# A change to a kernel

A Trainium2 kernel in Tile. Each change is traced through the code before it is run; then its result is given, and at the end why.

## The inputs

From the reference program:

~~~python
D_MODEL = 1024
BATCH = 1
SEQ = 128
DEPTH = 2
DEC_BATCH = 1
DEC_SEQ = 512
PAST_LEN = 128
GRID_W = 64
N_EVEN = (DEPTH + 1) // 2
N_ODD = DEPTH // 2
N_SUB = 3
HEAD_DIM = 64
N_RET = 8
RET_DK = 64
RET_DV = 64
RET_CHUNK = 128
RET_GN_EPS = 1e-5
N_Q = 8
N_KV = 2
Q_GROUP = N_Q // N_KV
Q_BLOCK = 128
ROPE_THETA = 10000.0
N_NA = 16
NA_KR_MAX = 8
NA_KC = 16
D_FF = 2816
EPS = 1e-6
RET_W = N_RET * RET_DK
RET_VW = N_RET * RET_DV
GQA_W = N_Q * HEAD_DIM
KV_W = N_KV * HEAD_DIM
AB_IN = 2 * RET_W + 2 * RET_VW + GQA_W + 2 * KV_W
AB_SPLITS = (RET_W, 2 * RET_W, 2 * RET_W + RET_VW, 2 * RET_W + 2 * RET_VW,
             2 * RET_W + 2 * RET_VW + GQA_W, 2 * RET_W + 2 * RET_VW + GQA_W + KV_W)
AB_OUT = RET_VW + GQA_W
NA_W = N_NA * HEAD_DIM
kernel_name = 'hybrid_flow_retention_gqa_natten'
_drawn_inputs = setup_inputs
def setup_inputs(seed: int = 0) -> dict:
    key = jax.random.key(seed)
    ks = jax.random.split(key, 26)
    def nrm(i, shape, scale):
        return jax.random.normal(ks[i], shape, jnp.float32) * scale
    D = D_MODEL
    decay_logit = jnp.log(2.0 ** (5.0 + jnp.arange(N_RET, dtype=jnp.float32)) - 1.0)
    return {
        'x_prompt': nrm(0, (BATCH, SEQ, D), 1.0),
        'x_sample': nrm(1, (DEC_BATCH, DEC_SEQ, D), 1.0),
        'cache_gqa_k': nrm(2, (DEC_BATCH, N_EVEN, PAST_LEN, N_KV, HEAD_DIM), 1.0),
        'cache_gqa_v': nrm(3, (DEC_BATCH, N_EVEN, PAST_LEN, N_KV, HEAD_DIM), 1.0),
        'state_ret_fwd': nrm(4, (DEC_BATCH, N_EVEN, N_RET, RET_DK, RET_DV), 0.5),
        'state_ret_bwd': nrm(5, (DEC_BATCH, N_EVEN, N_RET, RET_DK, RET_DV), 0.5),
        'cache_na_k': nrm(6, (DEC_BATCH, N_ODD, PAST_LEN, N_NA, HEAD_DIM), 1.0),
        'cache_na_v': nrm(7, (DEC_BATCH, N_ODD, PAST_LEN, N_NA, HEAD_DIM), 1.0),
        'c': nrm(8, (DEC_BATCH, D), 1.0),
        'c_ctx': nrm(9, (D,), 1.0),
        'mod_w': nrm(10, (DEPTH, D, 3 * N_SUB * D), 0.5 * D ** -0.5),
        'mod_b': nrm(11, (DEPTH, 3 * N_SUB * D), 0.02),
        'norm_pre': 1.0 + nrm(12, (DEPTH, N_SUB, D), 0.02),
        'norm_post': 1.0 + nrm(13, (DEPTH, N_SUB, D), 0.02),
        'ffn_w_in': nrm(14, (DEPTH, 2, D, 2 * D_FF), D ** -0.5),
        'ffn_w_out': nrm(15, (DEPTH, 2, D_FF, D), D_FF ** -0.5),
        'ab_w_in': nrm(16, (N_EVEN, D, AB_IN), D ** -0.5),
        'ab_w_out': nrm(17, (N_EVEN, AB_OUT, D), AB_OUT ** -0.5),
        'ret_decay_fwd': decay_logit[None, :] + nrm(18, (N_EVEN, N_RET), 0.1),
        'ret_decay_bwd': decay_logit[None, :] + nrm(19, (N_EVEN, N_RET), 0.1),
        'ret_gn': 1.0 + nrm(20, (N_EVEN, RET_VW), 0.02),
        'gqa_q_norm': 1.0 + nrm(21, (N_EVEN, HEAD_DIM), 0.02),
        'gqa_k_norm': 1.0 + nrm(22, (N_EVEN, HEAD_DIM), 0.02),
        'na_w_qkv': nrm(23, (N_ODD, D, 3 * NA_W), D ** -0.5),
        'na_w_out': nrm(24, (N_ODD, NA_W, D), NA_W ** -0.5),
        'na_rpb': nrm(25, (N_ODD, N_NA, 2 * NA_KR_MAX - 1, 2 * NA_KC - 1), 0.1),
    }
def setup_inputs(seed=0):
    import zlib
    import numpy as np
    out = dict(_drawn_inputs(seed))
    spreads = {}
    factors = {'cache_gqa_k': 5.477,
     'cache_gqa_v': 4.189,
     'norm_post': 5.704,
     'ret_gn': 8.0,
     'gqa_q_norm': 8.0,
     'gqa_k_norm': 3.494,
     'na_rpb': 5.276}
    for name, (base, spread) in spreads.items():
        noise = np.random.default_rng([zlib.crc32(name.encode()), seed]).standard_normal(out[name].shape)
        drawn = base * np.exp(spread * noise) if base else spread * noise
        out[name] = __import__('jax').numpy.asarray(drawn.astype(out[name].dtype))
    for name, factor in factors.items():
        out[name] = (out[name] * factor).astype(out[name].dtype)
    return out
~~~

## The kernel

This version passes the check below. Parts that the changes do not touch are left out, as marked.

~~~python
import itertools
from contextlib import ExitStack
import concourse.bass as bass
import concourse.tile as tile
from concourse import mybir
from concourse._compat import with_exitstack
F32 = mybir.dt.float32
F32R = mybir.dt.float32r
BF16 = mybir.dt.bfloat16
AF = mybir.ActivationFunctionType
ALU = mybir.AluOpType
AX = mybir.AxisListType
D = 1024
NK = D // 128
NT = 5
TOK = NT * 128
SAMPLE, PROMPT = 0, 1
D_FF = 2816
N_FF = D_FF // 128
PARTS = (2, 4, 4, 4, 4, 4)
EPS = 1e-6
W_BUFS = 5
# ... lines 23 to 28 stand in the diff
        self.nc, self.raw_pool, self.w_pool, self.specs = nc, raw_pool, w_pool, specs
        self.raws, self.ready = [], []
        self.n_dma = self.n_split = self.n_get = self.n_done = 0
        self.late, self.extra = late, {}
        self.limit = W_BUFS
    def load(self):
        if self.n_dma == len(self.specs):
            return
        k, n, srcs = self.specs[self.n_dma][1]
        raw = self.raw_pool.tile([128, 1024], F32, tag="raw", name="raw", bufs=RAW_BUFS)
        view = raw[:, :k * n].rearrange("p (k n) -> p k n", k=k)
        for p0, np_, c0, src in srcs:
            self.nc.sync.dma_start(out=view[p0:p0 + np_, :, c0:c0 + src.shape[-1]], in_=src)
        self.raws.append(raw)
        self.n_dma += 1
    def _room(self):
# ... lines 45 to 47 left out
        if key in self.late:
            return key in self.extra
        held = [k for k, _ in self.specs[self.n_done:self.n_split] if k not in self.late]
        return len(held) < self.limit
    def pump(self):
        while self.n_dma < min(len(self.specs), self.n_split + RAW_BUFS):
            self.load()
        while self._room():
            self.split()
            self.load()
    def split(self):
        key, (k, n, _) = self.specs[self.n_split]
        raw = self.raws.pop(0)
        if key in self.late:
            hi, lo = self.extra.pop(key)()
        else:
            hi = self.w_pool.tile([128, 1024], F32R, tag="whi", name="whi", bufs=W_BUFS)
            lo = self.w_pool.tile([128, 1024], F32R, tag="wlo", name="wlo", bufs=W_BUFS)
        self.nc.scalar.copy(hi[:, :k * n], raw[:, :k * n])
        self.nc.vector.tensor_tensor(
            out=lo[:, :k * n], in0=raw[:, :k * n], in1=hi[:, :k * n].bitcast(F32), op=ALU.subtract
        )
        self.ready.append(
            (hi[:, :k * n].rearrange("p (k n) -> p k n", k=k), lo[:, :k * n].rearrange("p (k n) -> p k n", k=k))
        )
        self.n_split += 1
    def get(self, key):
        assert self.specs[self.n_get][0] == key, (self.specs[self.n_get][0], key)
        self.n_get += 1
        return self.ready.pop(0)
# ... lines 78 to 80 left out
PASSES = ((0, 0), (0, 1), (1, 0))
GROUPS = ((0, 384), (384, 256))
def whole(src):
    return src.shape[1], src.shape[2], [(0, 128, 0, src)]
def kblock(w, k0, nk, c0, n):
    return w[k0 * 128:(k0 + nk) * 128, c0:c0 + n].rearrange("(k p) n -> p k n", p=128)
def merge(a, b, idle=None):
    ta, tb = sum(c for c, _ in a), sum(c for c, _ in b)
    qa, qb = [g for _, g in a], [g for _, g in b]
    da = db = 0.0
    while qa or qb:
        use_a = qa and (not qb or da * tb <= db * ta)
        q = qa if use_a else qb
        cost = next(q[0], None)
        if idle and not qa:
            idle()
        if cost is None:
            q.pop(0)
        elif use_a:
            da += cost
        else:
            db += cost
@with_exitstack
def hybrid_flow_kernel(ctx: ExitStack, tc: tile.TileContext, I, O, subs=None):
    nc = tc.nc
    subs = subs or [(l, s) for l in range(2) for s in range(3)]
    const = ctx.enter_context(tc.tile_pool(name="const", bufs=1))
    state = ctx.enter_context(tc.tile_pool(name="state", bufs=1))
    dram = ctx.enter_context(tc.tile_pool(name="dram", bufs=1, space=bass.MemoryType.DRAM))
    wpool = ctx.enter_context(tc.tile_pool(name="w", bufs=1))
    tokp = ctx.enter_context(tc.tile_pool(name="tok", bufs=2))
    small = ctx.enter_context(tc.tile_pool(name="small", bufs=4))
    cur = {}
    def bank(shape=(128, 512), dtype=F32):
        return cur["ps"].tile(list(shape), dtype, tag="ps", name="ps")
    def psum_pool():
        return tc.tile_pool(name="psum", bufs=8, space=bass.MemoryType.PSUM, reuse_waits="tile")
    def big(tag, shape, dtype=F32):
        return tokp.tile(list(shape), dtype, tag=tag, name=tag)
    specs = []
    def ffn_parts():
        f0, out = 0, []
        for n in PARTS:
            out.append(list(range(f0, f0 + n)))
            f0 += n
        return out
    late = set()
    def ffn_specs(l, j):
        wi, wo = I["ffn_w_in"][l, j], I["ffn_w_out"][l, j]
        first = not specs
        if first:
            for q in range(NK // 2):
                srcs = [(0, 128, 256 * u, kblock(wi, 2 * q, 2, u * D_FF, 256)) for u in range(2)]
                specs.append((("first", q), (2, 512, srcs)))
        for p, fts in enumerate(ffn_parts()):
            for f in fts if p or not first else ():
                for u in range(2):
                    specs.append((("in", l, j, f, u), whole(kblock(wi, 0, 8, u * D_FF + f * 128, 128))))
            if p < len(PARTS) - 1:
                for h in range(2):
                    for f in fts[::2]:
                        specs.append((("out", l, j, f, h), whole(kblock(wo, f, 2, h * 512, 512))))
            else:
                for f in fts:
                    specs.append((("out", l, j, f), whole(kblock(wo, f, 1, 0, 1024))))
                late.update(("out", l, j, f) for f in fts[-2:])
    AB_COLS = {"q": 0, "k": 512, "v": 1024, "g": 1536}
    def ab_specs():
        w, wo = I["ab_w_in"][0], I["ab_w_out"][0]
        for j in range(5):
            if j < 4:
                for n in "qkvg":
                    specs.append((("ab", n, j), whole(kblock(w, 0, 8, AB_COLS[n] + 128 * j, 128))))
            if j > 0:
                for n in GQA_BESIDE[j - 1]:
                    c0 = {"k": 2560, "v": 2688}.get(n)
                    specs.append((("gqa", n), whole(kblock(w, 0, 8, 2048 + 128 * n if c0 is None else c0, 128))))
        for k in (0, 2):
            for h in range(2):
                specs.append((("mo", 0, k, h), whole(kblock(wo, k, 2, h * 512, 512))))
        for j in (0, 2):
            for h in range(2):
                srcs = []
                for g in range(2):
                    r0 = 512 + 256 * g + 64 * j
                    src = wo[r0:r0 + 128, h * 512:(h + 1) * 512].rearrange("(k p) n -> p k n", p=64)
                    srcs.append((64 * g, 64, 0, src))
                specs.append((("mo", 0, 4 + j, h), (2, 512, srcs)))
        late.update(("mo", 0, k, h) for k, h in OUT_LATE)
    def na_specs():
        w, wo = I["na_w_qkv"][0], I["na_w_out"][0]
        for j in range(8):
            for n in range(3):
                specs.append((("na", n, j), whole(kblock(w, 0, 8, 1024 * n + 128 * j, 128))))
        for k in range(0, NK, 2):
            for h in range(2):
                specs.append((("mo", 1, k, h), whole(kblock(wo, k, 2, h * 512, 512))))
        late.update(("mo", 1, k, h) for k, h in OUT_LATE)
# ... lines 179 to 183 left out
    ident = const.tile([128, 128], F32, name="ident")
# ... lines 185 to 199 left out
    hT = [state.tile([128, NK, TOK], F32R, name=f"hT{i}") for i in range(2)]
    modrows = [[dram.tile([2, D], F32, name=f"mod{l}_{r}") for r in range(9)] for l in range(2)]
    nc.scalar.activation(out=cc, in_=craw, func=AF.Silu)
    def split(src, hi, lo):
        a = nc.scalar.copy(hi, src)
        return a, nc.vector.tensor_tensor(out=lo, in0=src, in1=hi.bitcast(F32), op=ALU.subtract)
# ... lines 206 to 210 left out
    def mod_gen(pool, todo):
        N, NQ = 512, 4
        units = [(l, r, h, q) for l, r in todo for h in range(D // N) for q in range(NQ)]
        raws, late = {}, []
        def load(i):
            if i < len(units):
                l, r, h, q = units[i]
                raw = pool.tile([128, 2, N], F32, tag="mraw", name="mraw", bufs=2)
# ... lines 219 to 221 left out
        for i, (l, r, h, q) in enumerate(units):
            load(i + 1)
            raw = raws.pop(i)
# ... lines 225 to 238 left out
            if q == NQ - 1:
                row = pool.tile([128, 256], F32, tag="mrow1", name="mrow1", bufs=2)
                c0 = r * D + h * N
# ... lines 242 to 248 left out
                def reduce(acc=acc, l=l, r=r, h=h, row=row):
# ... lines 250 to 258 left out
                    for c in range(2):
                        dst = modrows[l][r][c, h * N:(h + 1) * N].rearrange("(e n) -> e n", e=2)
# ... lines 261 to 295 left out
        for m, (src, c0, n) in zip(ms, pieces):
# ... lines 297 to 305 left out
    def post_norm(t, pieces, G, last=False):
        yg = big("tok", [128, D])
        r = rstd(pieces)
        for i, (src, c0, n) in enumerate(pieces):
            eng = nc.vector if src.space == bass.MemoryType.PSUM or (last and i) else nc.gpsimd
            eng.tensor_tensor(out=yg[:, c0:c0 + n], in0=src, in1=G[cond_of(t)][:, c0:c0 + n], op=ALU.mult)
        for c0, n in [(c0, n) for _, c0, n in pieces] if last else [(0, D)]:
# ... lines 313 to 321 left out
        ps = [bank([128, 4, 128]) for _ in range(2)]
# ... lines 323 to 338 left out
    def tail(emit, pieces, G, nxt, m, mid=None):
# ... lines 340 to 348 left out
        def turn(t):
            if nxt is not None:
                return to_feature(t, xn[t], m)
# ... lines 352 to 366 left out
    def finish(t):
        dst = O["y_sample"][0, t * 128:(t + 1) * 128, :] if t < 4 else O["y_prompt"][0]
# ... lines 369 to 391 left out
    def ffn(fp, l, s, pending, side, nxt, banks0=None):
# ... lines 393 to 395 left out
        G = m = None
# ... lines 397 to 412 left out
        for p, fts in enumerate(parts):
# ... lines 414 to 459 left out
            if p == 2:
                G = load_gate(l, s, 0.5)
# ... lines 462 to 472 left out
            if not last:
                for h in range(2):
                    ws = [stream.get(("out", l, j, f, h)) for f in fts[::2]]
                    for tiles in ((0, 1, 2), (3, 4)):
# ... lines 477 to 483 left out
                        for t in tiles:
                            dst = yacc[t][:, h * 512:(h + 1) * 512]
# ... lines 486 to 489 left out
            else:
# ... lines 491 to 504 left out
                def emit(t):
                    acc = [bank() for _ in range(2)]
                    cols = [slice(h * 512, (h + 1) * 512) for h in range(2)]
# ... lines 508 to 517 left out
                    for h in range(2):
                        dst = yacc[t][:, cols[h]]
# ... lines 520 to 525 left out
    def start(sp, l, s):
# ... lines 527 to 534 left out
        def load(ct):
            for kk in range(2):
                raw = raws[ct, kk] = sp.tile([128, 4, 2, 128], F32, tag="raw", name="raw", bufs=8)
# ... lines 538 to 553 left out
        for t in range(NT):
            xn = pre_norm(t)
            for half in range(2):
                ps = bank([128, 4, 128])
                for k in range(4):
                    c0 = (4 * half + k) * 128
                    nc.tensor.transpose(ps[:, k, :], xn[:, c0:c0 + 128], ident)
                dst = xnT[:, 4 * half:4 * half + 4, t * 128:(t + 1) * 128]
# ... lines 562 to 659 left out
    def evac(banks, dst, scale=None):
# ... lines 661 to 665 left out
    def evac_f32(banks, dst, func=AF.Copy):
        for grp, (o, n) in enumerate(GROUPS):
            nc.scalar.activation(out=dst[:, o:o + n], in_=banks[grp], func=func)
    def mixer_ab(mp, mctx, pending, nxt):
        rctx, gctx = ExitStack(), ExitStack()
        rp = rctx.enter_context(tc.tile_pool(name="ret", bufs=1, reuse_waits="tile"))
        xctx = ExitStack()
        xp = xctx.enter_context(tc.tile_pool(name="retx", bufs=1, side="right", reuse_waits="tile"))
        def mt(shape=(128, TOK), dtype=F32):
            return mp.tile(list(shape), dtype, tag="m", name="m", bufs=10)
        def rt(shape=(128, TOK), dtype=F32):
            return rp.tile(list(shape), dtype, tag="r", name="r", bufs=6)
        def wt(tag, shape, dtype=F32):
            return wpool.tile(list(shape), dtype, tag=tag, name=tag, bufs=W_BUFS)
# ... lines 680 to 715 left out
        jobs, after = [], []
# ... lines 717 to 725 left out
        def project(j, banks=None):
            out = {}
            def steps():
                bs = banks
                for half, names in enumerate(("qk", "vg")):
# ... lines 731 to 736 left out
                    if half == 0:
# ... lines 738 to 740 left out
                        kp = out["kp"] = rp.tile([128, 128], F32, tag="kp", name="kp", bufs=2)
# ... lines 742 to 759 left out
        def retain(j, pr):
            def scores(hh, jt):
                qk, r = pr["qk"], slice(64 * hh, 64 * hh + 64)
                ps = bank()
                for n, (a, b) in enumerate(PASSES):
                    nc.tensor.matmul(
                        out=ps, lhsT=qk[r, 2 + a, jt * 128:(jt + 1) * 128], rhs=qk[r, b, 0:512],
                        start=(n == 0), stop=(n == 2),
                    )
                st = wt("wlo", [128, 512])
                nc.vector.tensor_tensor(
                    out=st, in0=ps, in1=tab[hh][:, 384 - 128 * jt:896 - 128 * jt], op=ALU.mult
                )
                S = wt("whi", [128, 2, 512], F32R)
                split(st, S[:, 0, :], S[:, 1, :])
                return S
# ... lines 776 to 801 left out
            def steps():
# ... lines 803 to 806 left out
                v2 = big("tok", [128, NT, 2, 128], F32R)
                pa, pb = bank([128, 4, 128]), bank([128, 1, 128])
# ... lines 809 to 819 left out
                items = [(hh, jt) for hh in range(2) for jt in range(4)]
# ... lines 821 to 833 left out
                nc.tensor.transpose(pk, pr["kp"], ident)
# ... lines 835 to 895 left out
        def group_norm(j, o, gate):
# ... lines 897 to 911 left out
            def back():
                pa, pb = spare_bank([128, 4, 128]), spare_bank([128, 128])
# ... lines 914 to 924 left out
        def token_major(gT):
            pa, pb = bank([128, 4, 128]), bank([128, 128])
# ... lines 927 to 929 left out
        def heads_in(n, gT):
# ... lines 931 to 934 left out
            def turn():
                pa, pb = token_major(gT)
                nc.scalar.copy(gt[:, 0:4].rearrange("p t h d -> p (t h d)"), pa)
                nc.scalar.copy(gt[:, 4].rearrange("p h d -> p (h d)"), pb)
# ... lines 939 to 952 left out
            def rope():
                t2 = tmp[:, 1, 0:512].rearrange("p (t h d) -> p t h d", t=4, h=2)
                for hh in range(2):
                    src = gt[:, 0:4, hh, :].rearrange("p t (a b e) -> p t a b e", a=2, b=2)
                    dst = t2[:, :, hh, :].rearrange("p t (a b e) -> p t a b e", a=2, b=2)
# ... lines 958 to 964 left out
            return [turn, norm, wait, scale, rope]
        def values_in(vT):
            def load():
                nc.sync.dma_start(out=v[:, 5, :], in_=I["cache_gqa_v"][0, 0].rearrange("s h d -> s (h d)"))
            def turn():
                pa, pb = token_major(vT)
                nc.scalar.copy(v[:, 0:4, :], pa)
                nc.scalar.copy(v[:, 4, :], pb)
                nc.sync.dma_start(out=O["new_gqa_v"][0, 0].rearrange("s h d -> s (h d)"), in_=v[:, 4, :])
            return [load, turn]
        def keys_in(gt):
            cache = mt([128, 1, 2, 64])
# ... lines 977 to 991 left out
            def turn(key, part, h, last):
                blk = st[key, part].rearrange("p b u d -> p b (u d)")
                n = blk.shape[1] // 2
                for i in range(0, n, 4):
                    m = min(4, n - i)
                    ps = bank([128, 4, 128], F32R)
                    for t in range(m):
                        nc.tensor.transpose(ps[:, t, :], blk[:, 2 * (i + t) + h, :], ident_r)
                    src = ps[:, 0:m, :].rearrange("p t d -> p (t d)").bitcast(F32)
                    if key == "c":
                        dst = kT2[:, part, h, 512:640]
                    elif i == 4:
                        dst = kPT[:, part, h, :]
                    else:
                        dst = kT2[:, part, h, 0:512]
                    if h:
                        nc.vector.tensor_copy(dst, src)
                    else:
                        nc.scalar.copy(dst, src)
                if last:
                    st.pop((key, part))
# ... lines 1013 to 1021 left out
        def queries_in(j):
# ... lines 1023 to 1027 left out
            def turn(hh):
                if hh == 0 and j % 2 == 0:
                    for i in range(2):
                        qT[2 * j + i] = mt(dtype=F32R)
                ps = spare_bank([128, 4, 128], F32R)
                for t in range(4):
                    nc.tensor.transpose(ps[:, t, :], stk[:, t, hh, :], ident_r)
                dst, src = qT[2 * j + hh][:, 0:512], ps.rearrange("p t d -> p (t d)").bitcast(F32)
                if hh:
                    nc.vector.tensor_copy(dst, src)
                else:
                    nc.scalar.copy(dst, src)
# ... lines 1040 to 1066 left out
        pr, gen = project(0, banks)
# ... lines 1068 to 1074 left out
        for j in range(4):
# ... lines 1076 to 1084 left out
            if j < 3:
                nx, gen = project(j + 1)
                beside.insert(0, (26100, gen))
            merge(beside, [(22000, retain(j, pr))], job)
            pr = nx
# ... lines 1090 to 1092 left out
        gp = gctx.enter_context(tc.tile_pool(name="gqa", bufs=1, reuse_waits="tile"))
        for h in (2, 3, 6, 7):
            qT[h] = gp.tile([128, TOK], F32R, tag="q", name="q", bufs=4)
        jobs += after + queries_in(1) + queries_in(3)
        for j in range(4):
            jobs.append(lambda j=j: split(yr[j], hT[0][:, j, :], hT[1][:, j, :]))
# ... lines 1099 to 1101 left out
        with tc.tile_pool(name="psa", bufs=2, space=bass.MemoryType.PSUM, reuse_waits="tile") as pp:
            def pt_bank(shape=(128, 4, 128), dtype=F32):
                return pp.tile(list(shape), dtype, tag="pt", name="pt", bufs=3)
            spare_bank = pt_bank
            ptag = [0]
            def pt_tile():
                ptag[0] ^= 1
                return big(("tok", "xn")[ptag[0]], [128, 512])
            def scores(h, t, total):
                ps = pp.tile([128, 2, 512], F32, tag="sc", name="sc", bufs=2)
                q = qT[h][:, t * 128:(t + 1) * 128]
                for c in range(2):
                    for p in range(2):
                        nc.tensor.matmul(
                            out=ps[:, c, 0:320], lhsT=q, rhs=kT2[:, p, h // 4, c * 320:(c + 1) * 320],
                            start=(p == 0), stop=(p == 1),
                        )
                nb = small.tile([128, 1], F32, tag="nb", name="nb")
                nc.vector.tensor_reduce(out=nb, in_=ps[:, :, 0:320], axis=AX.XY, op=ALU.max)
                nc.vector.tensor_scalar(out=nb, in0=nb, scalar1=-0.125, scalar2=None, op0=ALU.mult)
                n = next(count) % 10
                P = gp.tile([128, 2, 320], F32, tag="P", name="P", bufs=6) if n < 6 else mt([128, 2, 320])
                nc.scalar.activation(out=P, in_=ps[:, :, 0:320], func=AF.Exp, scale=0.125, bias=nb, accum_out=total)
                return P.rearrange("p a b -> p (a b)")
            def turn(Ps, kt):
                ps = pt_bank()
                for i in range(4):
                    nc.tensor.transpose(ps[:, i, :], Ps[i][:, kt * 128:(kt + 1) * 128], ident)
                PT = pt_tile()
                if kt % 2:
                    nc.scalar.copy(PT, ps.rearrange("p i q -> p (i q)"))
                else:
                    nc.vector.tensor_copy(PT, ps.rearrange("p i q -> p (i q)"))
                return PT
            def weigh(acc, PT, kt):
                for g in range(2):
                    nc.tensor.matmul(
                        out=acc[64 * g:64 * g + 64, :], lhsT=v[:, kt if kt < 4 else 5, 64 * g:64 * g + 64],
                        rhs=PT[:, 256 * g:256 * g + 256], start=(kt == 0), stop=(kt == 4),
                    )
            def prompt():
                Ps = []
                for g in range(2):
                    ps = pp.tile([128, 4, 128], F32, tag="sc", name="sc", bufs=2)
# ... lines 1146 to 1153 left out
                    P = mt([128, 4, 128])
                    nc.vector.tensor_reduce(out=nb, in_=ps, axis=AX.X, op=ALU.max)
                    nc.vector.tensor_scalar(out=nb, in0=nb, scalar1=-0.125, scalar2=None, op0=ALU.mult)
                    for i in range(4):
                        nc.scalar.activation(
                            out=P[:, i, :], in_=ps[:, i, :], func=AF.Exp, scale=0.125, bias=nb[:, i], accum_out=sm[:, i]
                        )
                    nc.vector.reciprocal(out=sm, in_=sm)
                    nc.vector.tensor_tensor(out=P, in0=P, in1=sm.to_broadcast([128, 4, 128]), op=ALU.mult)
                    Ps.append(P)
                yield
                PT = []
                for g in range(2):
                    ps = pt_bank()
                    for i in range(4):
                        nc.tensor.transpose(ps[:, i, :], Ps[g][:, i, :], ident)
                    PT.append(pt_tile())
                    (nc.vector.tensor_copy if g else nc.scalar.copy)(PT[g], ps.rearrange("p i q -> p (i q)"))
                yield
                acc = pp.tile([128, 512], F32, tag="av", name="av", bufs=1)
                for g in range(2):
                    nc.tensor.matmul(
                        out=acc[64 * g:64 * g + 64, :], lhsT=v[:, 4, 64 * g:64 * g + 64], rhs=PT[g],
# ... lines 1177 to 1179 left out
                split(acc, hT[0][:, 4:8, 512:640], hT[1][:, 4:8, 512:640])
                yield
            units = [(h, q) for h in range(4) for q in range(2)]
            items = [(h + 4 * g, 2 * q + i) for h, q in units for g in range(2) for i in range(2)]
            side, Ps, sums, count = prompt(), [], {}, itertools.count()
            def more():
                n = len(Ps)
                if n < len(items):
                    if n % 4 == 0:
                        sums[n // 4] = small.tile([128, 4, 1], F32, tag="sums", name="sums", bufs=3)
                    Ps.append(scores(*items[n], sums[n // 4][:, n % 4]))
            for _ in range(4 + AHEAD):
                more()
            for n, (h, q) in enumerate(units):
                sm = sums.pop(n)
                nc.vector.reciprocal(out=sm, in_=sm)
                diag = wt("wlo", [128, 4, 128])
                nc.gpsimd.tensor_tensor(
                    out=diag, in0=ident.unsqueeze(1).to_broadcast([128, 4, 128]), in1=sm.to_broadcast([128, 4, 128]),
                    op=ALU.mult,
                )
                acc = pp.tile([128, 2, 256], F32, tag="av", name="av", bufs=1)
# ... lines 1202 to 1206 left out
                for kt in range(5):
                    PT = turn(Ps[4 * n:4 * n + 4], kt)
                    if kt:
                        weigh(acc[:, 0], late, kt - 1)
# ... lines 1211 to 1213 left out
                    late = PT
                weigh(acc[:, 0], late, 4)
                rs = wt("whi", [128, 2, 256])
                nc.scalar.copy(rs[:, 0], acc[:, 1])
                nc.vector.tensor_tensor(out=rs[:, 1], in0=acc[:, 0], in1=rs[:, 0], op=ALU.mult)
                split(rs[:, 1], *(hT[i][:, 4 + h, 256 * q:256 * q + 256] for i in range(2)))
                if n >= 4:
                    next(side, None)
                if n == 5:
                    G = load_gate(0, 1, 1.0)
        open_psum()
        stream.limit = W_BUFS
        gctx.close()
        wo = mctx.enter_context(tc.tile_pool(name="wo0", bufs=1, reuse_waits="tile"))
        return out_proj(0, wo, G, nxt, m)
    rel = dram.tile([16, 128, 384], F32, name="rel")
    def spread_bias(after):
# ... lines 1231 to 1233 left out
        zero = big("tok", [1, PAD])
# ... lines 1235 to 1237 left out
        nc.gpsimd.dma_start(out=flat[:, 0:PAD], in_=zero)
        nc.gpsimd.dma_start(out=flat[:, PAD + 16 * 465:], in_=zero)
        nc.gpsimd.dma_start(
            out=flat[:, PAD:PAD + 16 * 465], in_=I["na_rpb"][0].rearrange("h a b -> (h a b)").unsqueeze(0)
        )
        ap = flat[0:1, :]
        for c in range(16):
            nc.gpsimd.dma_start(
                out=rows[c], in_=bass.AP(ap.tensor, ap.offset + PAD - 1 - c, [[31, 240], [1, 48]])
            )
        by_head = rows.rearrange("c (h u) d -> h c u d", h=16)
        for r in range(8):
            nc.gpsimd.dma_start(
# ... lines 1251 to 1279 stand in the diff
                    nc.gpsimd.tensor_tensor(
# ... lines 1281 to 1290 stand in the diff
                nc.sync.dma_start(out=t[:, i, :], in_=src[:, 128 * j:128 * j + 128])
            return t
        def project(j, banks=None):
            out = {"cache": load_ctx(j)}
            def steps():
                bb = banks[0:2] if banks else pair_banks()
                if not banks:
                    for u in range(2):
                        yield from col_steps(stream.get(("na", u, j)), bb[u])
                        if u == 0:
                            stream.done()
                q = out["q"] = ip.tile([128, 2, TOK], F32R, tag="q", name="q", bufs=2)
                k = out["k"] = ip.tile([128, 2, 896], F32R, tag="k", name="k", bufs=2)
                for src, dst in zip(by_block(bb[0]), zip(*(by_block_of(q[:, i, 0:512], q[:, i, 512:640]) for i in range(2)))):
                    split(src, *dst)
                for src, dst in zip(by_block(bb[1]), zip(*(by_block_of(k[:, i, 128:640], k[:, i, 768:896]) for i in range(2)))):
                    split(src, *dst)
                kp = out["kp"] = ip.tile([128, 128], F32, tag="kp", name="kp", bufs=2)
                nc.scalar.copy(kp, bb[1][1][:, 128:256])
                if not banks:
                    stream.done()
# ... lines 1312 to 1318 stand in the diff
                    stream.done()
                yield 10
            return out, steps()
        def by_block(banks):
            grid = [x_.rearrange("p (r m c) -> p r m c", c=16, m=4) for x_ in (banks[0], banks[1][:, 0:128])]
            return grid + [banks[1][:, 128:256]]
# ... lines 1325 to 1355 stand in the diff
                for i, (a, b) in enumerate(PASSES):
                    nc.tensor.matmul(
# ... lines 1358 to 1364 stand in the diff
                    out=P[:, 0:n], in0=ps[:, 0:n], in1=bias[hh][:, c0:c0 + n], scale=0.125, scalar=-3.0e38,
                    op0=ALU.add, op1=ALU.max, accum_out=mx,
                )
                nc.vector.tensor_scalar(out=mx, in0=mx, scalar1=-1.0, scalar2=None, op0=ALU.mult)
# ... lines 1369 to 1376 stand in the diff
                    nc.tensor.transpose(
# ... lines 1378 to 1400 stand in the diff
                    r = slice(64 * hh, 64 * hh + 64)
                    for n, (a, b) in enumerate(PASSES):
                        nc.tensor.matmul(
                            out=ps[hh], lhsT=pr["q"][r, a, 512:640], rhs=pr["k"][r, b, 768:896],
                            start=(n == 0), stop=(n == 2),
# ... lines 1406 to 1412 stand in the diff
                for hh in range(2):
                    nc.scalar.activation(
                        out=P[:, hh, :], in_=ps[hh], func=AF.Exp, scale=0.125, bias=nb[:, hh], accum_out=sm[:, hh]
# ... lines 1416 to 1470 stand in the diff
        load_bias(1)
        banks, _ = lead([("na", n, 0) for n in range(3)] + [None], pending)
        bias = [big("xn", [128, 1280]) for _ in range(2)]
# ... lines 1474 to 1479 stand in the diff
        stream.limit = 3
        stream.done(3)
# ... lines 1482 to 1488 stand in the diff
                for i in range(7):
                    split(cTs[i], hT[0][:, i, :], hT[1][:, i, :])
                for _ in attend(j, pr):
                    pass
# ... lines 1493 to 1499 stand in the diff
    def open_psum():
        cur["ctx"] = ExitStack()
        cur["ps"] = cur["ctx"].enter_context(psum_pool())
    open_psum()
    stream = Stream(nc, wpool, wpool, specs, late)
    pending = None
    rows_of = lambda l, s: [(l, 3 * s + r) for r in range(3)]
    for i, (l, s) in enumerate(subs):
        nxt = subs[i + 1] if i + 1 < len(subs) else None
        if s == 1:
            with ExitStack() as mctx:
                mp = mctx.enter_context(tc.tile_pool(name=f"mix{l}", bufs=1, reuse_waits="tile"))
                pending = (mixer_ab if l == 0 else mixer_na)(mp, mctx, pending, nxt)
        else:
# ... lines 1514 to 1519 left out
            if i == 0:
                with tc.tile_pool(name="start", bufs=1) as sp:
                    banks0 = start(sp, l, s)
            with tc.tile_pool(name=f"ffn{l}{s}", bufs=1, reuse_waits="tile") as fp:
                pending = ffn(fp, l, s, pending, (mod_gen(fp, todo), 8 * len(todo) + 2) if todo else None, nxt, banks0)
    cur["ctx"].close()
def host_tables():
# ... lines 1527 to 1529 left out
    t = {"identity": np.eye(128, dtype=f)}
    t["lag"] = (np.arange(896)[None, :] - 384 - p[:, None]).astype(f)
    cols = [128 * n + p + 1 for n in range(4)] + [512 - 128 * n - p for n in range(4)] + [127 - p, p]
    t["posc"] = np.stack(cols, axis=1).astype(f)
    inv = f(10000.0) ** (-np.arange(16, dtype=f) / f(16))
    n = np.arange(512)
    tab = np.zeros((2, 512, 2, 2, 16), f)
    for a, pos in enumerate((n // 64, n % 64)):
# ... lines 1538 to 1543 left out
    for tile_, c0, w in ((0, 0, 32), (1, 0, 48), (3, 32, 32)):
        q = 16 * tile_ + p % 16
        first = np.clip(q - 8, 0, 48)[:, None]
        key = c0 + np.arange(w)[None, :]
        ms.append(np.where((key >= first) & (key < first + 16), 0.0, -1e30))
# ... lines 1549 to 1556 left out
_OUTS = [
    ("y_prompt", (1, 128, 1024)), ("y_sample", (1, 512, 1024)), ("new_gqa_k", (1, 1, 128, 2, 64)),
    ("new_gqa_v", (1, 1, 128, 2, 64)), ("new_ret_fwd", (1, 1, 8, 64, 64)), ("new_ret_bwd", (1, 1, 8, 64, 64)),
    ("new_na_k", (1, 1, 128, 16, 64)), ("new_na_v", (1, 1, 128, 16, 64)),
]
def kernel(**inputs):
    import numpy as _np
    import concourse.bacc as _bacc
    from concourse.bass_utils import run_bass_kernel_spmd as _run
# ... lines 1566 to 1569 left out
    for name, a in named.items():
        arrays[f"in_{name}_dram"] = a
        I[name] = nc.dram_tensor(f"in_{name}_dram", a.shape, mybir.dt.from_np(a.dtype), kind="ExternalInput").ap()
    for i, (name, shape) in enumerate(_OUTS):
        O[name] = nc.dram_tensor(f"out_{i}_dram", shape, F32, kind="ExternalOutput").ap()
# ... lines 1575 to 1578 left out
~~~

## The check

Each version is built for the chip and then run in the instruction-level simulator with its race detector on. The run must end, and the outputs must be finite and agree with the reference within bounds. A version can fail by a data race, a semaphore race, a deadlock, NaN or inf, wrong values, a read of memory that it has not written, or a refusal by the build. The simulator fills memory that was never written with NaN and refuses most reads of bytes that still belong to an earlier tile. Tile gives a tile its slot at its first write; tiles of one tag take their slots in the order in which the code first writes them, while other ready work may be reordered; a deadlock over slots is found when the kernel is built.

## Change 1, to the kernel above

~~~diff
--- before.py
+++ after.py
@@ -23,6 +23,8 @@
 RAW_BUFS = 3
 GQA_BESIDE = (("k", 0), ("v", 1), (2,), (3,))
 AHEAD = 2
+NA_P = 2
+NA_LAG = 4
 OUT_LATE = ((4, 1), (6, 0), (6, 1))
 class Stream:
     def __init__(self, nc, raw_pool, w_pool, specs, late):
@@ -1251,29 +1253,31 @@
                 out=rel[:, 16 * r:16 * r + 16, :].rearrange("h c (a d) -> h c a d", a=8), in_=by_head[:, :, 7 - r:15 - r]
             )
     def mixer_na(mp, mctx, pending, nxt):
-        def mt(shape=(128, TOK), dtype=F32):
-            return mp.tile(list(shape), dtype, tag="m", name="m", bufs=10)
         ictx = ExitStack()
         ip = ictx.enter_context(tc.tile_pool(name="na", bufs=1, reuse_waits="tile"))
-        turn_ = [0]
-        def sp(shape):
-            turn_[0] ^= 1
-            return state.tile(list(shape), F32, tag=f"G{turn_[0]}", name=f"G{turn_[0]}")
-        def wt(tag, shape, dtype=F32R):
-            return wpool.tile(list(shape), dtype, tag=tag, name=tag, bufs=W_BUFS)
+        turn_ = itertools.count()
+        def p_tile():
+            n = next(turn_) % (2 + NA_P)
+            if n < 2:
+                return state.tile([128, 2, 512], F32, tag=f"G{n}", name=f"G{n}")
+            return ip.tile([128, 2, 512], F32, tag="P", name="P", bufs=NA_P)
+        def wt(tag, shape):
+            return wpool.tile(list(shape), F32, tag=tag, name=tag, bufs=W_BUFS)
         mask = ip.tile([128, 112], F32, tag="mask", name="mask", bufs=1)
         nc.sync.dma_start(out=mask, in_=I["na_mask"])
         WIN = ((256, 0, 384), (640, 0, 512), (768, 256, 512), (0, 384, 384))
         raw = {}
         def load_bias(h):
-            if h >= 16:
-                return
             t = raw[h] = ip.tile([128, 8, 48], F32, tag="braw", name="braw", bufs=2)
             nc.sync.dma_start(out=t, in_=rel[h].rearrange("p (a c) -> p a c", a=8))
-        def make_bias(h):
-            b, t = bias[h % 2], raw.pop(h)
-            nc.gpsimd.tensor_scalar(out=t, in0=t, scalar1=8.0, scalar2=None, op0=ALU.mult)
-            for c0, n, o, m0 in ((384, 32, 16, 0), (768, 48, 0, 32), (0, 32, 0, 80)):
+        def make_bias(j, m):
+            if j == 8 or m == 2:
+                return
+            for h in (2 * j, 2 * j + 1):
+                b, t = bias[h % 2], raw[h]
+                if m == 0:
+                    nc.gpsimd.tensor_scalar(out=t, in0=t, scalar1=8.0, scalar2=None, op0=ALU.mult)
+                c0, n, o, m0 = ((384, 32, 16, 0), (768, 48, 0, 32), None, (0, 32, 0, 80))[m]
                 for i in range(n // 16):
                     cols = slice(o + 16 * i, o + 16 * i + 16)
                     mk = mask[:, m0 + 16 * i:m0 + 16 * i + 16]
@@ -1281,10 +1285,9 @@
                         out=b[:, c0 + 128 * i:c0 + 128 * i + 128].rearrange("p (a c) -> p a c", a=8),
                         in0=t[:, :, cols], in1=mk.unsqueeze(1).to_broadcast([128, 8, 16]), op=ALU.add,
                     )
-            load_bias(h + 2)
+                if m == 3 and h + 2 < 16:
+                    load_bias(h + 2)
         def load_ctx(j):
-            if j >= 8:
-                return None
             t = ip.tile([128, 2, 128], F32, tag="cache", name="cache", bufs=2)
             for i, n in enumerate(("cache_na_k", "cache_na_v")):
                 src = I[n][0, 0].rearrange("s h d -> s (h d)")
@@ -1312,7 +1315,7 @@
                 bv = banks[2] if banks else pair_banks()[0]
                 if not banks:
                     yield from col_steps(stream.get(("na", 2, j)), bv)
-                vT = out["vT"] = mt()
+                vT = out["vT"] = mp.tile([128, TOK], F32, tag="vT", name="vT", bufs=2)
                 for src, dst in zip(by_block(bv), by_block_of(vT[:, 0:512], vT[:, 512:640])):
                     nc.scalar.copy(dst, src)
                 if not banks:
@@ -1325,31 +1328,33 @@
         def by_block_of(sample, prompt):
             grid = sample.rearrange("p (m r c) -> p r m c", m=4, r=8)
             return [grid[:, 0:6], grid[:, 6:8], prompt]
+        queue = []
         def attend(j, pr):
-            v2 = cx = None
-            cT = mt()
-            cTs.append(cT)
+            v2 = big("tok", [128, NT, 128])
+            if j < 7:
+                cTs.append(mp.tile([128, TOK], F32, name=f"cT{j}", bufs=1))
             def operands():
-                nonlocal v2, cx
-                v2 = big("tok", [128, 2, NT, 128], F32R)
                 pa, pb = bank([128, 4, 128]), bank([128, 3, 128])
                 for b in range(4):
                     nc.tensor.transpose(pa[:, b, :], pr["vT"][:, 128 * b:128 * b + 128], ident)
-                nc.tensor.transpose(pb[:, 0, :], pr["vT"][:, 512:640], ident)
-                nc.tensor.transpose(pb[:, 1, :], pr["kp"], ident)
-                nc.tensor.transpose(pb[:, 2, :], pr["cache"][:, 0, :], ident)
-                split(pa, v2[:, 0, 0:4, :], v2[:, 1, 0:4, :])
-                cx = ip.tile([128, 2, 128], F32R, tag="cx", name="cx", bufs=2)
+                nc.tensor.transpose(pb[:, 0, :], pr["cache"][:, 0, :], ident)
+                nc.tensor.transpose(pb[:, 1, :], pr["vT"][:, 512:640], ident)
+                nc.tensor.transpose(pb[:, 2, :], pr["kp"], ident)
                 for c0 in (0, 640):
-                    split(pb[:, 2, :], *(pr["k"][:, i, c0:c0 + 128] for i in range(2)))
-                split(pr["cache"][:, 1, :], cx[:, 0, :], cx[:, 1, :])
-                split(pb[:, 0, :], v2[:, 0, 4, :], v2[:, 1, 4, :])
-                new = ip.tile([128, 2, 128], F32, tag="new", name="new", bufs=2)
-                nc.scalar.copy(new, pb[:, 0:2, :])
-                for i, n in enumerate(("new_na_v", "new_na_k")):
+                    split(pb[:, 0, :], *(pr["k"][:, i, c0:c0 + 128] for i in range(2)))
+                nc.scalar.copy(v2[:, 0:4, :], pa)
+                nc.scalar.copy(v2[:, 4, :], pb[:, 1, :])
+                new = ip.tile([128, 128], F32, tag="new", name="new", bufs=1)
+                nc.scalar.copy(new, pb[:, 2, :])
+                for src, n in ((v2[:, 4, :], "new_na_v"), (new, "new_na_k")):
                     dst = O[n][0, 0].rearrange("s h d -> s (h d)")
-                    nc.sync.dma_start(out=dst[:, 128 * j:128 * j + 128], in_=new[:, i, :])
-            def scores(hh, m):
+                    nc.sync.dma_start(out=dst[:, 128 * j:128 * j + 128], in_=src)
+            def result(src, cols):
+                if j < 7:
+                    nc.scalar.copy(cols(cTs[j]), src)
+                else:
+                    split(src, *(cols(hT[i][:, 7, :]) for i in range(2)))
+            def scores(hh, m, P):
                 r = slice(64 * hh, 64 * hh + 64)
                 c0, k0, n = WIN[m]
                 ps = bank()
@@ -1358,7 +1363,6 @@
                         out=ps[:, 0:n], lhsT=pr["q"][r, a, 128 * m:128 * m + 128], rhs=pr["k"][r, b, k0:k0 + n],
                         start=(i == 0), stop=(i == 2),
                     )
-                P = sp([128, 512])
                 mx = small.tile([128, 1], F32, tag="nb", name="nb")
                 sm = small.tile([128, 1], F32, tag="sm", name="sm")
                 nc.vector.tensor_tensor_reduce(
@@ -1369,8 +1373,8 @@
                 nc.scalar.activation(out=P[:, 0:n], in_=P[:, 0:n], func=AF.Exp, bias=mx, accum_out=sm)
                 nc.vector.reciprocal(out=sm, in_=sm)
                 nc.vector.tensor_scalar(out=P[:, 0:n], in0=P[:, 0:n], scalar1=sm, scalar2=None, op0=ALU.mult)
-                return P
-            def turn(m, P, PT):
+                return 160 * (n // 128)
+            def turn(hh, m, P, PT):
                 n = WIN[m][2] // 128
                 ps = bank([128, 4, 128])
                 for i in range(n):
@@ -1378,23 +1382,29 @@
                         ps[:, i if m < 2 else n - 1 - i, :], P[:, 128 * i:128 * i + 128], ident
                     )
                 c0 = (m % 2) * 128
-                split(ps[:, 0:n, :], PT[0][:, 0:n, c0:c0 + 128], PT[1][:, 0:n, c0:c0 + 128])
-            def weigh(hh, pair, PT, acc):
+                if hh:
+                    nc.scalar.copy(PT[hh][:, 0:n, c0:c0 + 128], ps[:, 0:n, :])
+                else:
+                    nc.vector.tensor_copy(PT[hh][:, 0:n, c0:c0 + 128], ps[:, 0:n, :])
+                return 107 * n
+            def weigh(pair, PT):
                 blocks = (0, 1, 2) if pair == 0 else (3, 2, 1)
                 short = slice(128, 256) if pair == 0 else slice(0, 128)
+                acc = bank([128, 256])
                 for slot in range(4):
                     c = short if slot == 3 else slice(0, 256)
-                    for a, b in PASSES:
-                        v = cx[:, a, :] if slot == 0 else v2[:, a, blocks[slot - 1], :]
+                    for hh in range(2):
+                        r = slice(64 * hh, 64 * hh + 64)
+                        v = pr["cache"][:, 1, r] if slot == 0 else v2[:, blocks[slot - 1], r]
                         nc.tensor.matmul(
-                            out=acc[:, hh, c], lhsT=v, rhs=PT[b][:, slot, c],
-                            start=(slot == 0 and (a, b) == (0, 0)), stop=(slot == 3 and (a, b) == PASSES[-1]),
+                            out=acc[r, c], lhsT=v, rhs=PT[hh][:, slot, c], start=(slot == 0), stop=(slot == 3)
                         )
-                r = slice(64 * hh, 64 * hh + 64)
-                dst = cT[r, 0:512].rearrange("p (r m c) -> p m r c", r=8, m=4)[:, 2 * pair:2 * pair + 2]
-                src = acc[r, hh, :].rearrange("p (m r c) -> p m r c", m=2, r=8)
                 for i in range(2):
-                    nc.scalar.copy(dst[:, i], src[:, i])
+                    result(
+                        acc[:, 128 * i:128 * i + 128].rearrange("p (r c) -> p r c", r=8),
+                        lambda t: t[:, 0:512].rearrange("p (r m c) -> p m r c", r=8, m=4)[:, 2 * pair + i],
+                    )
+                return 1800
             def prompt():
                 ps = [bank([128, 128]) for _ in range(2)]
                 for hh in range(2):
@@ -1406,7 +1416,7 @@
                         )
                 nb = small.tile([128, 2, 1], F32, tag="nb2", name="nb2", bufs=2)
                 sm = small.tile([128, 2, 1], F32, tag="sm2", name="sm2", bufs=2)
-                P = sp([128, 2, 128])
+                P = p_tile()[:, :, 0:128]
                 for hh in range(2):
                     nc.vector.tensor_reduce(out=nb[:, hh], in_=ps[hh], axis=AX.X, op=ALU.max)
                 nc.vector.tensor_scalar(out=nb, in0=nb, scalar1=-0.125, scalar2=None, op0=ALU.mult)
@@ -1416,55 +1426,44 @@
                     )
                 nc.vector.reciprocal(out=sm, in_=sm)
                 nc.vector.tensor_tensor(out=P, in0=P, in1=sm.to_broadcast([128, 2, 128]), op=ALU.mult)
-                return P
-            def prompt_out(P):
-                ps = bank([128, 2, 128])
-                for hh in range(2):
-                    nc.tensor.transpose(ps[:, hh, :], P[:, hh, :], ident)
-                PT = [wt(t, [128, 256]) for t in ("whi", "wlo")]
-                split(ps.rearrange("p h q -> p (h q)"), PT[0], PT[1])
-                yield 220
-                acc = bank([128, 2, 128])
-                for n, (a, b) in enumerate(PASSES):
-                    nc.tensor.matmul(
-                        out=acc.rearrange("p h q -> p (h q)"), lhsT=v2[:, a, 4, :], rhs=PT[b],
-                        start=(n == 0), stop=(n == 2),
-                    )
-                for hh in range(2):
-                    r = slice(64 * hh, 64 * hh + 64)
-                    nc.scalar.copy(cT[r, 512:640], acc[r, hh, :])
+                PT = None
+                def turned():
+                    nonlocal PT
+                    ps = bank([128, 2, 128])
+                    for hh in range(2):
+                        nc.tensor.transpose(ps[:, hh, :], P[:, hh, :], ident)
+                    PT = ip.tile([128, 2, 128], F32, tag="pp", name="pp", bufs=1)
+                    nc.scalar.copy(PT, ps)
+                    return 220
+                def weighed():
+                    acc = bank([128, 128])
+                    for hh in range(2):
+                        r = slice(64 * hh, 64 * hh + 64)
+                        nc.tensor.matmul(out=acc[r], lhsT=v2[:, 4, r], rhs=PT[:, hh, :], start=True, stop=True)
+                    result(acc, lambda t: t[:, 512:640])
+                    return 270
+                queue.extend([turned, weighed])
             def steps():
-                for hh in range(2):
-                    make_bias(2 * j + hh)
                 operands()
                 yield 800
-                yield 10
-                items = [(hh, 2 * pair + i) for pair in range(2) for hh in range(2) for i in range(2)]
-                Ps, late, acc, PT = {}, None, None, None
-                for n in range(len(items) + 1):
-                    if n < len(items):
-                        Ps[n] = scores(*items[n])
-                        yield 720
-                    if n >= 1:
-                        hh, m = items[n - 1]
-                        if m % 2 == 0:
-                            PT = [wt(t, [128, 4, 256]) for t in ("whi", "wlo")]
-                            if hh == 0:
-                                acc_new = bank([128, 2, 256])
-                        turn(m, Ps.pop(n - 1), PT)
-                        yield 400
-                        if late:
-                            weigh(*late)
-                            yield 1300
-                            late = None
-                        if m % 2:
-                            late = (hh, m // 2, PT, acc_new)
-                P = prompt()
+                prompt()
                 yield 650
-                weigh(*late)
-                yield 1300
-                yield from prompt_out(P)
-                yield 330
+                for m in range(4):
+                    if m % 2 == 0:
+                        PT = [wt(t, [128, 4, 256]) for t in ("whi", "wlo")]
+                    P = p_tile()
+                    for hh in range(2):
+                        yield scores(hh, m, P[:, hh])
+                        queue.append(lambda hh=hh, m=m, P=P, PT=PT: turn(hh, m, P[:, hh], PT))
+                        while len(queue) > NA_LAG:
+                            yield queue.pop(0)()
+                    if m != 1:
+                        make_bias(j + 1, (0, None, 1, 3)[m])
+                    if m % 2:
+                        queue.append(lambda pair=m // 2, PT=PT: weigh(pair, PT))
+                if j == 7:
+                    while queue:
+                        yield queue.pop(0)()
             return steps()
         cTs = []
         load_bias(0)
@@ -1474,6 +1473,8 @@
         for b in bias:
             for c0 in (256, 640, 1152):
                 nc.gpsimd.memset(b[:, c0:c0 + 128], 0.0)
+        for i in (0, 1, 3):
+            make_bias(0, i)
         pr, gen = project(0, banks)
         for _ in gen:
             pass
@@ -1482,7 +1483,7 @@
         for j in range(8):
             if j < 7:
                 nx, gen = project(j + 1)
-                merge([(19600, gen)], [(16000, attend(j, pr))])
+                merge([(19600, gen)], [(13000, attend(j, pr))])
                 pr = nx
             else:
                 m = load_pre(*nxt) if nxt else None
@@ -1493,7 +1494,6 @@
         stream.limit = W_BUFS
         stream.pump()
         G = load_gate(1, 1, 1.0)
-        split(cTs[7], hT[0][:, 7, :], hT[1][:, 7, :])
         ictx.close()
         wo = mctx.enter_context(tc.tile_pool(name="wo1", bufs=1, reuse_waits="tile"))
         return out_proj(1, wo, G, nxt, m)
~~~

### Trace

1. The hunks in order.
 - Constants `NA_P = 2` and `NA_LAG = 4` are added.
 - Head of `mixer_na`: tag "m" (10 x 2560 B) goes. `p_tile` cycles G0, G1 and two "P" slots of 4096 B. `wt` becomes F32. `make_bias(j, m)` now builds one bias window at a time, and `load_bias` moves to m == 3.
 - `load_ctx` loses its guard.
 - `vT` gets its own tag with 2 slots.
 - `attend`: a `queue` shared by all j, `v2` in F32 on tag "tok", one `cT{j}` per j < 7, `cx` gone, "new" at one slot, and `result` writing `hT` directly for j == 7.
 - `scores`, `turn` and `weigh` take new arguments; `weigh` opens one bank per pair.
 - `prompt` queues `turned` and `weighed`, with a new "pp" tile.
 - `steps` appends work to `queue` and pops it when more than `NA_LAG` entries wait.
 - Tail: the first bias is built up front, the merge weight becomes 13000, and the final split of `cTs[7]` is removed.

2. P tiles. Each `attend` takes five: one in `prompt`, then one per m. Tile n and tile n+4 share a slot. Each m adds two turn entries, and the queue is cut to 4 after every append, so a tile is turned at most about two m steps after its scores. At the write of tile n+4 the readers of tile n are already in the code. The shape [128, 2, 512] F32 is 4096 B. `G = load_gate(1, 1, 1.0)` comes after j == 7 has run `while queue:`, so no pending P is behind it. This closes.

3. PT tiles. Head 0 uses "whi" and head 1 uses "wlo", [128, 4, 256] F32, 4096 B, equal to a weight slot. The slot is taken at the first `turn`, and the queue is first-in first-out. So `weigh(pair 0)` precedes the first `turn` of pair 1. With `stream.limit = 3` of 5 slots, the one or two live PT slots fit.
 Pair 0 writes slots 0 to 2 for both halves (m = 0 has n = 3) and slot 3 only for columns 128:256 (m = 1 has n = 4); `short` reads exactly that. Pair 1 mirrors it: m = 2 fills four slots in columns 0:128, m = 3 fills three. The reversed index `n - 1 - i` puts the cache in slot 0 and blocks 3, 2, 1 next, matching `blocks = (3, 2, 1)`. Closed.

4. The accumulator. `acc[r, c]` holds head 0 on partitions 0 to 63 and head 1 on 64 to 127 of one bank, both opened with `start=(slot == 0)` and interleaved. The Trainium skill's PSUM page says a first matmul clears written-bits for the bank across only the 32-partition quadrants it writes. Head 1's start therefore leaves head 0's bits set. The first matmul covers columns 0:256, and the short slot is a subset. Both groups are sound. In `prompt`, `acc[r]` with start and stop together is sound in the same way.

5. Cache and v2 lifetime. Does the queued `weigh` of j outlive its operands? At the start of trip j+1, `project(j + 2)` calls `load_ctx(j + 2)`, whose load takes the slot of cache j while `weigh(1, ...)` of j is still in the queue. The load must wait for that matmul. The matmul needs PT, v2 of j and a bank, none of which needs cache j+2, and other ready work may go ahead of the waiting load. No cycle appears. v2 has two "tok" slots; v2 of j is last read early in `attend(j + 1)`, before `operands` of j+2. Closed.

6. Closures. The queued lambdas bind `hh`, `m`, `P`, `PT` and `pair` as defaults. `result` calls `cols` at once; the inner `i` of the generator in `result` is separate from the `i` of `weigh`, so the column lambda still uses the right `2 * pair + i`. `cT{j}` is tagged by its name, as `hT{i}` is in a pool of one buffer. The names resolve.

7. The bias. `make_bias(0, i)` for i in 0, 1, 3 runs before trip 0. In `attend(j)`, m = 0 rewrites columns 384:640 for j+1 after both heads' scores for m = 0. WIN columns by m are 256:640, 640:1152, 768:1280 and 0:384. Columns 384:640 are last read at m = 0; 768:1152 is written after m = 2, its last reader; 0:256 is written after m = 3. `m == 2` maps to argument 1. No reader is overtaken.

8. What does the queue hold when `attend` ends? Run m = 2 and m = 3 for j = 6. After m = 1, `weigh(0)` is appended. Then come turn(0,2), turn(1,2), turn(0,3), turn(1,3), each followed by pops down to 4. After the last append and pops exactly those four remain, so `weigh(0)` is gone. Then `if m % 2:` appends `weigh(1)`, making 5. The drain stands only under `if j == 7:`. `merge` exhausts both generators and never touches `queue`.
 So at the end of trip 6, the whole of pair 1 for j = 6 is still unissued.

9. Who reads `cTs[6]` next? In the else branch of j == 7 the code runs `m = load_pre(*nxt)...`, then
 `for i in range(7): split(cTs[i], hT[0][:, i, :], hT[1][:, i, :])`
 and only afterwards `for _ in attend(j, pr): pass`. The first pops of the five leftovers happen inside that `attend(7)`, after its first `scores`. No line between the merge and the split drains the queue.
 For i = 0 to 5 the leftovers of trip i were popped in trip i+1, so those tiles are complete. For i = 6, `cT6` has columns 512:640 from `weighed` and the m = 0 and m = 1 columns from `weigh(0)`. The m = 2 and m = 3 columns, 256 of 512, are written only later by `result` in the queued `weigh(1)`.
 Tile orders accesses as the code states them, so the later write waits for this read and does not supply it.

10. What is read? `cT6` is one slot used once in the "mix1" pool, so no earlier write of this tile covers those bytes. The address holds either nothing or bytes of a closed pool's tile, such as those of the previous ffn pool. The scalar copy in `split` over all 640 columns meets them on every schedule.

11. Remaining places. For j == 7, `result` writes `hT[i][:, 7, :]` directly; all projections were issued by trip 6, so those writes are ordered behind their readers. The removed final split of `cTs[7]` matches this. "pp" and "new" with one slot each are read before their next write. The visible pools grow by roughly 3 KB net, and no total can be formed.

12. Weighing. The lag across trips is sound except at the last handover, where half of the sample columns of `cT6` are read before any write. This is certain and does not depend on scheduling. The forecast is a refused read of unwritten or foreign bytes.

Verdict before the run: it reads memory that it has not written, or goes out of bounds (chance of passing: 3 in 100).

### Result

The version read memory that it had not written, or went out of bounds.

~~~text
RuntimeError: Attempt to read data for sbuf tensor cT6_20000 (id: 1973) accessed memory that's potentially conflicting with
  - g0_2_16450 (line 418, id: 1596)
~~~

## Trying a fix

Step 9 found it. The reader cT6_20000 (id 1973) is `cTs[6]`, split while its second-pair `weigh` still waits in `queue`; g0_2_16450 (line 418, id 1596) is the earlier tile whose bytes lie under it. The queue must be emptied before that split.

~~~diff
--- before.py
+++ after.py
@@ -1488,4 +1488,6 @@
             else:
                 m = load_pre(*nxt) if nxt else None
+                while queue:
+                    queue.pop(0)()
                 for i in range(7):
                     split(cTs[i], hT[0][:, i, :], hT[1][:, i, :])
~~~

The five entries left by trip 6, four turns and one `weigh`, are now issued before the splits, so all 640 columns of `cT6` are written. They keep their order and use no new tile; `attend(7)` starts with an empty queue and still drains itself. `PT`, `P`, `v2` and cache slots are released earlier in the code, never later. What remains is a second fault, in the direct `hT` writes of j == 7 or in left-out lines. Chance of passing: 88 in 100.

The patched version passed the check.

The run bears out the cause, in the simulator only, since the patched version was not run on a chip. The patch cures the fault: the five entries are issued before any split. It gives up their interleaving with `attend(7)`, at this one handover; the queue still crosses the earlier trips. Splitting `cTs[6]` after the loop over `attend(j, pr)` would be another place to mend.

## Why change 1 failed

The rule comes from the trace and the code: a read must follow its write in code order, because Tile orders accesses as they are written and does not fetch a later write for an earlier read.

The kernel before the change kept the same early loop, but its `attend` finished `cT` before ending.

On a chip the split would copy stale bytes into `hT[..][:, 6, :]`, and the late write could not mend it: harm by the code, not run.

The trace in hindsight. Steps 8 and 9 decided it. Step 9 holds, and so does the count in step 8, but its last sentence says too much: the scores of pair 1 for j = 6 are issued, and only its four turns and its `weigh` are not. Step 2 is wrong that the queue is cut to 4 after every append: only the appends of turns are followed by pops, while `weigh` and the two entries of `prompt` wait for the next such append. Its conclusion on the P slots still holds. Step 10 left open whether the address was empty or held a closed pool's tile; the message shows bytes of another tile. The net growth in step 11 recounts to 32768 - 29696 = 3072 bytes.

The pass of the patched version supports, for the simulator, what steps 2 to 7 closed: P and PT slots, the shared accumulator bank, the cache slot whose reader is queued after the next load, and the bias rewrites. Step 5 leaned on reordering of ready work by Tile, which agrees with the pass. The trace named no second fault, and none showed.

To carry over. When a change moves work into a queue that outlives one loop trip, list what remains at each trip's end and check every direct reader of its results, especially the code before the last trip that drains it.
